# A change to a kernel

A Trainium2 kernel in Tile. Each change is traced through the code before it is run; then its result is given, and at the end why.

## The inputs

From the reference program:

~~~python
D_MODEL = 1024
BATCH = 1
SEQ = 1024
DEPTH = 2
DEC_BATCH = 1
DEC_SEQ = 64
PAST_LEN = 2048
CHUNK = 64
N_A = DEPTH // 2
N_B = DEPTH - N_A
EPS = 1e-6
D_INNER = 2 * D_MODEL
SSM_HEAD_DIM = 64
SSM_HEADS = D_INNER // SSM_HEAD_DIM
SSM_GROUPS = 4
HEADS_PER_GROUP = SSM_HEADS // SSM_GROUPS
SSM_STATE = 128
CONV_W = 4
CONV_DIM = D_INNER + 2 * SSM_GROUPS * SSM_STATE
IN_PROJ = D_INNER + CONV_DIM + SSM_HEADS
ATT_HEAD_DIM = 64
ATT_HEADS = D_MODEL // ATT_HEAD_DIM
ATT_DIM = ATT_HEADS * ATT_HEAD_DIM
BAND_CHUNKS = 8
BAND_PAST = BAND_CHUNKS * CHUNK
REL_CLIP = 256
FFN_HIDDEN = ((8 * D_MODEL + 3 * 256 - 1) // (3 * 256)) * 256
kernel_name = 'hybrid_ssd_chunkband_stream_step'
_drawn_inputs = setup_inputs
def setup_inputs(seed: int = 0) -> dict:
    key = jax.random.key(seed)
    ks = jax.random.split(key, 24)
    f32 = jnp.float32
    def nrm(k, shape, scale):
        return scale * jax.random.normal(k, shape, f32)
    cache_rows = min(BAND_PAST, PAST_LEN)
    dt0 = jnp.exp(jax.random.uniform(ks[10], (N_A, SSM_HEADS), f32, math.log(1e-3), math.log(1e-1)))
    dt_bias = dt0 + jnp.log(-jnp.expm1(-dt0))
    A_log = jnp.log(jax.random.uniform(ks[11], (N_A, SSM_HEADS), f32, 1.0, 16.0))
    return {
        'x_prompt': nrm(ks[0], (BATCH, SEQ, D_MODEL), 1.0),
        'x_sample': nrm(ks[1], (DEC_BATCH, DEC_SEQ, D_MODEL), 1.0),
        'state_ssm': nrm(ks[2], (N_A, DEC_BATCH, SSM_HEADS, SSM_HEAD_DIM, SSM_STATE), 0.5),
        'state_conv': nrm(ks[3], (N_A, DEC_BATCH, CONV_W - 1, CONV_DIM), 1.0),
        'cache_k': nrm(ks[4], (DEC_BATCH, cache_rows, ATT_HEADS, ATT_HEAD_DIM), 1.0),
        'cache_v': nrm(ks[5], (DEC_BATCH, cache_rows, ATT_HEADS, ATT_HEAD_DIM), 1.0),
        'norm_w': 1.0 + nrm(ks[6], (DEPTH, 4, D_MODEL), 0.05),
        'ssm_w_in': nrm(ks[7], (N_A, D_MODEL, IN_PROJ), D_MODEL ** -0.5),
        'ssm_conv_w': nrm(ks[8], (N_A, CONV_W, CONV_DIM), CONV_W ** -0.5),
        'ssm_conv_b': nrm(ks[9], (N_A, CONV_DIM), 0.02),
        'ssm_dt_bias': dt_bias,
        'ssm_A_log': A_log,
        'ssm_D': 1.0 + nrm(ks[12], (N_A, SSM_HEADS), 0.1),
        'ssm_norm_w': 1.0 + nrm(ks[13], (N_A, D_INNER), 0.05),
        'ssm_w_out': nrm(ks[14], (N_A, D_INNER, D_MODEL), D_INNER ** -0.5),
        'kv_norm_w': 1.0 + nrm(ks[15], (D_MODEL,), 0.05),
        'w_kv': nrm(ks[16], (D_MODEL, 2 * ATT_DIM), D_MODEL ** -0.5),
        'attn_w_q': nrm(ks[17], (N_B, D_MODEL, ATT_DIM), D_MODEL ** -0.5),
        'attn_rel_bias': nrm(ks[18], (N_B, ATT_HEADS, 2 * REL_CLIP + 1), 0.3),
        'attn_w_o': nrm(ks[19], (N_B, ATT_DIM, D_MODEL), ATT_DIM ** -0.5),
        'ffn_w_in': nrm(ks[20], (DEPTH, D_MODEL, 2 * FFN_HIDDEN), D_MODEL ** -0.5),
        'ffn_w_out': nrm(ks[21], (DEPTH, FFN_HIDDEN, D_MODEL), FFN_HIDDEN ** -0.5),
    }
def setup_inputs(seed=0):
    import zlib
    import numpy as np
    out = dict(_drawn_inputs(seed))
    spreads = {}
    factors = {}
    for name, (base, spread) in spreads.items():
        noise = np.random.default_rng([zlib.crc32(name.encode()), seed]).standard_normal(out[name].shape)
        drawn = base * np.exp(spread * noise) if base else spread * noise
        out[name] = __import__('jax').numpy.asarray(drawn.astype(out[name].dtype))
    for name, factor in factors.items():
        out[name] = (out[name] * factor).astype(out[name].dtype)
    return out
~~~

## The kernel

This version passes the check below. Parts that the changes do not touch are left out, as marked.

~~~python
from contextlib import ExitStack
import concourse.bass as bass
import concourse.tile as tile
from concourse import mybir
from concourse.masks import make_identity
from concourse._compat import with_exitstack
F32 = mybir.dt.float32
F32R = mybir.dt.float32r
I32 = mybir.dt.int32
AF = mybir.ActivationFunctionType
ALU = mybir.AluOpType
PSUM = bass.MemoryType.PSUM
DRAM = bass.MemoryType.DRAM
P = 128
D = 1024
KD = D // P
# ... lines 17 to 19 left out
SL = [(0, 384), (384, 384), (768, 320)]
# ... lines 21 to 30 left out
WIN = 640
# ... lines 32 to 44 left out
EP_W, ER_W, EQ_W = ((1.5, 9.4, 12.0, 1.5), (4.0, 9.4, 12.0, 0.0)), (4.0, 8.9, 8.9, 4.0), (5.0, 8.0)
# ... lines 46 to 49 left out
RWP = 3000, 0, 0
KBUF = 5
RAWB, HLB, SGB = 2, 3, 5
NR, NRX = 16, 13
PGS = (0,), (1,), (2,), (3,), (4,), (5,)
NB0 = 6
HF = FT // 2
ORD = [i + HF * e for i in range(HF) for e in range(2)]
# ... lines 58 to 63 stand in the diff
WCH = ((6, 5), (0, 6))
BIG, TOP = 1e30, 3e38
NACC = 3
RL, RP = 0.274060676, (-5.145514965, 10.804858208, -11.997578621, 8.987062454)
LP = (
    0.9999999952872192, -0.49999902422775894, 0.33329962416592135, -0.24954133655590638, 0.19675939255794184,
    -0.15305592567202259, 0.1060365487830191, -0.05695953421233773, 0.01985146233978301, -0.003244025172564292,
)
# ... lines 72 to 79 left out
def nwc(layer, i):
    return C_NW + (layer * 4 + i) * 8
class Stream:
# ... lines 83 to 87 left out
    def _step(self, task):
        try:
            got = next(task[2])
        except StopIteration:
            self.tasks.remove(task)
# ... lines 93 to 97 left out
    def pump(self):
        moved = True
        while moved:
            moved = False
            for task in list(self.tasks):
                if task[0] <= self.t and (task[1] is None or task[1]()):
# ... lines 104 to 108 left out
    def wait_for(self, cond):
        for _ in range(4000):
            if cond():
                return
            self.t += 0.25
            self.pump()
        raise RuntimeError("side tasks are stuck")
    def flush(self):
        self.wait_for(lambda: not self.tasks)
class Ring:
    def __init__(self, pool, tag, bufs, shape, dtype=F32):
        self.pool, self.tag, self.bufs, self.shape, self.dtype = pool, tag, bufs, shape, dtype
        self.live = 0
    def free(self, n=1):
        return self.live + n <= self.bufs
    def get(self):
        assert self.free(), self.tag
        self.live += 1
        return self.pool.tile(self.shape, self.dtype, tag=self.tag, bufs=self.bufs, name=self.tag)
    def put(self, n=1):
        self.live -= n
        assert self.live >= 0, self.tag
def take(*rings):
    for r in rings:
        if r.free():
            return r.get(), r
    raise AssertionError("no tile is free")
class Cells:
# ... lines 137 to 145 left out
    def get(self):
        if not self.left():
            for rm in self.rings:
                r = rm[0]
                if rm[1] and r.free():
                    rm[1] -= 1
                    self.cur = dict(t=r.get(), ring=rm, left=r.shape[1] // self.n, live=0, all=r.shape[1] // self.n)
                    break
            else:
                raise AssertionError("no cell is free")
        c = self.cur
        i = c["all"] - c["left"]
        c["left"] -= 1
        c["live"] += 1
        return c["t"][:, i * self.n:(i + 1) * self.n], c
    def put(self, cell):
        c = cell[1]
        c["live"] -= 1
        if c["live"] == 0 and (c["left"] == 0 or c is self.cur):
            if c is self.cur:
                self.cur = None
            c["ring"][0].put()
            c["ring"][1] += 1
class Lent:
    def __init__(self, ring):
        self.ring, self.cap, self.live = ring, 0, 0
    def free(self):
        return self.live < self.cap and self.ring.free()
    def get(self):
        self.live += 1
        return self.ring.get()
    def put(self):
        self.live -= 1
        self.ring.put()
class Pairs:
    def __init__(self, ring):
        self.ring, self.cap, self.live = ring, 0, 0
    def free(self):
        return self.live < self.cap and self.ring.free(2)
    def get(self):
        self.live += 1
        return [self.ring.get().bitcast(F32R) for _ in range(2)]
    def put(self):
        self.live -= 1
        self.ring.put(2)
class Weights:
    def __init__(self, nc, raw, hl, half, tt):
        self.nc, self.raw, self.hl, self.half, self.tt = nc, raw, hl, half, tt
        self.tc, self.pri, self.nsc = None, 0, 0
# ... lines 195 to 198 left out
        self.hx, self.used = Ring(None, "hx", 0, hl.shape, hl.dtype), []
    def plan(self, *items):
        for it in items:
            it = dict(it)
            it["raw"], it["of"] = [], []
            self.lq.append(it)
            self.sq.append(it)
    def load(self):
        it = self.lq[0]
        ring = next(r for r in self.raws if r.free())
        r = ring.get()
        it["of"].append(ring)
        self.loaded = self.nc.sync.dma_start(r[:, :it.get("n", 1024)], it["src"][len(it["raw"])])
        if self.behind is not None:
            self.tc.add_manual_dep(self.loaded.ins, self.behind.ins.name, ORDER, reason="place in the order")
        it["raw"].append(r)
        if len(it["raw"]) == len(it["src"]):
            self.lq.pop(0)
    def advance(self):
        moved = True
        while moved:
            moved = False
            while self.lq and any(r.free() for r in self.raws):
                self.load()
            if self.sq and len(self.sq[0]["raw"]) == len(self.sq[0]["src"]):
                it = self.sq[0]
                moved = self.plain(it) if len(it["src"]) == 1 else self.pair(it)
    def room(self):
        return any(r.free() for r in (self.hl, self.hx, self.hp))
    def plain(self, it):
# ... lines 229 to 231 left out
        if it.get("kscale") is not None:
# ... lines 233 to 236 left out
        self.ready.append(self.sq.pop(0))
        return True
    def pair(self, it):
        r0, r1 = it["raw"]
        b11, b21, b12, b22 = r0[:, :512], r0[:, 512:], r1[:, :512], r1[:, 512:]
        if "T" not in it:
            if not self.tt.free(2):
# ... lines 244 to 246 left out
            g(ta[:, 512:], b22, b12, op=ALU.subtract)
            g(tb[:, :512], b12, b11, op=ALU.subtract)
            return True
        ta, tb = it["T"]
        if "b22" not in it and self.half.free():
            self.part(it, "b22", self.half, b22, self.nc.gpsimd, it["pacc"] and it["src"][1][:, 512:])
            it["of"][1].put()
            return True
        if "r0" not in it:
            if not self.room():
                return False
            self.part(it, "r0", self.hl, r0)
            self.ready.append(it)
            return False
        if "sums" not in it:
            v = self.nc.vector.tensor_tensor
            with self.tc.high_priority(self.pri):
                v(ta[:, :512], ta[:, 512:], b11, op=ALU.add)
                v(tb[:, 512:], b21, ta[:, :512], op=ALU.subtract)
# ... lines 266 to 268 left out
        for key, src in (("ta", ta), ("tb", tb)):
            if key not in it:
                if not self.room():
                    return False
                self.part(it, key, self.hl, src)
# ... lines 274 to 277 left out
        self.sq.pop(0)
        return True
    def part(self, it, key, ring, v, eng=None, acc=None):
        if ring is not self.half:
            ring = next(r for r in (self.hl, self.hx, self.hp) if r.free())
            self.used.append(ring)
        t, n = ring.get(), v.shape[1]
        h, lo = (t[0][:, :n], t[1][:, :n]) if type(t) is list else (t[:, 0, :n], t[:, 1, :n])
        if it.get("acc"):
            acc = it["src"][0]
        if acc is not None and acc is not False:
            with self.tc.high_priority(self.pri):
                self.nc.scalar.copy(h, v)
                self.nc.scalar.activation(lo, h, AF.Copy, scale=-1.0)
            self.nc.gpsimd.dma_start(lo, acc, accum_op=ALU.add)
            it[key] = h, lo
            return
        with self.tc.high_priority(self.pri):
            self.nc.scalar.copy(h, v)
# ... lines 297 to 304 stand in the diff
        for k in range(KD):
            sl, c = slice(k * P, (k + 1) * P), it["kscale"][:, k:k + 1]
            with self.tc.high_priority((2500, 2000, 1600)[self.nsc] if self.nsc < 3 else 1200 if self.nsc < 9 else 0):
                self.nc.vector.scalar_tensor_tensor(t[:, 1, sl], r[:, sl], c, t[:, 0, sl], op0=ALU.mult, op1=ALU.subtract)
        self.nsc += 1
        it["w"] = t[:, 0, :], t[:, 1, :]
    def get(self):
# ... lines 312 to 319 stand in the diff
    (P1, "r0", 0, 0), (P6, "ta", 0, 1), (P2, "r0", 512, 2), (P7, "ta", 512, 5),
    (P5, "tb", 0, 3), (P4, "tb", 512, 6), (P3, "b22", 0, 4),
]
@with_exitstack
def hybrid_kernel(
    ctx: ExitStack, tc, xT, pc, pb, sconv, h0T, ckT, cv, rbrow,
    w_in, w_dt, w_so, w_kv, w_q, w_o, w_f1, w_f2,
    yT_o, hp_o, hs_o, cst_o, kT_o, vT_o,
):
    nc = tc.nc
    V, A, G, PE = nc.vector, nc.scalar, nc.gpsimd, nc.tensor
    ctx.enter_context(tc.manual_schedule(engines={mybir.EngineType.PE}))
    st = Stream()
    def pool(es, name, bufs=1, **kw):
        return es.enter_context(tc.tile_pool(reuse_waits="tile", name=name, bufs=bufs, **kw))
# ... lines 335 to 347 left out
    G.memset(ones, 1.0)
# ... lines 349 to 351 left out
    for _ in range(17):
        PE.matmul(idle[:, :P], ones, ones, start=True, stop=True)
    rst = cp.tile([P, NCH, NG], F32, name="rst")
    x1d = dr.tile([P, KD, T], F32, name="x1d")
    x2d = dr.tile([P, KD, T], F32, name="x2d")
    x3d = dr.tile([P, KD, T], F32, name="x3d")
    yd_ = dr.tile([P, XT, T], F32, name="yscr")
    ac_ = dr.tile([HEADS, NCH * P], F32, name="ascr")
    od_ = dr.tile([P, KD, T], F32, name="oscr")
# ... lines 361 to 364 left out
    R = Ring(rp, "r", NR, [P, 1152])
    RX = Ring(None, "rx", 0, [P, 1024])
    W = Weights(
        nc, Ring(wp, "raw", RAWB, [P, 1024]), Ring(wp, "hl", HLB, [P, 2, 1024], F32R),
        Ring(None, "half", 0, [P, 2, 512], F32R), Ring(None, "tt", 0, [P, 1024]),
    )
    W.tc, W.lent, W.hp = tc, Lent(RX), Pairs(RX)
# ... lines 372 to 388 left out
    def passes(ps, w, rhs, ks, n, parts=2, first=True, last=True):
# ... lines 390 to 392 left out
        for i, (kw, k) in enumerate(ks):
# ... lines 394 to 401 left out
    def unit(w, u, n, evac, parts=2, pl=None):
        ps_ = mm("mm") if pl is None else pl.tile([P, 512], F32, tag="mm", name="mmx")
        passes(ps_, w, lambda k: u[k], [(k, k) for k in range(KD)], n, parts=parts)
        evac(ps_)
        st.pump()
    def ssum_start(n):
        t = nsb.tile([P, 384], F32, tag="ssum", bufs=3, name="ssum")
        if n % P:
            G.memset(t[:, n:], 0.0)
        return t
    def add_sq(ssum, src, n, first, eng=None):
        if first:
            A.activation(ssum[:, :n], src, AF.Square)
        else:
            q = nsb.tile([P, 384], F32, tag="sq", bufs=2, name="sq")
            A.activation(q[:, :n], src, AF.Square)
            (eng or G).tensor_tensor(ssum[:, :n], ssum[:, :n], q[:, :n], op=ALU.add)
    def rstd(ssum, inv, r, nb, more=None):
        sp = ax("nst")
        if more is None:
            for i in range(nb):
                PE.transpose(sp[:, i * P:(i + 1) * P], ssum[:, i * P:(i + 1) * P], ident)
        else:
            for j, t in enumerate((ssum, more)):
# ... lines 426 to 428 left out
        with tc.high_priority(HIP):
# ... lines 430 to 445 left out
    def bcast(r, a, n, rb=None):
# ... lines 447 to 449 left out
        if rb is None:
            rb = nsb.tile([P, 384], F32, tag="rb", bufs=1, name="rb")
        A.activation(rb[:, :n], bp[:, a:a + n], AF.Copy, scale=RL)
        return rb[:, :n]
    def rb_steps(ssum, n, out, wait=None, rb=None, more=None):
# ... lines 455 to 461 left out
    def apply_split(src, rb, wcol, n, dh, dl, eng=0):
# ... lines 463 to 495 left out
        for half in range(2):
# ... lines 497 to 500 left out
    def build_y():
        for q, half in ((0, 0), (1, 0), (0, 1), (1, 1), (2, 0), (3, 0), (2, 1), (3, 1)):
# ... lines 503 to 505 left out
            for kh in range(2):
# ... lines 507 to 510 left out
                rb = bcast(rst[:, c0:c1, g], a, n)
# ... lines 512 to 521 left out
    def project(qs, uq, y, src, after=None, early=None, pl=None, begun=None):
# ... lines 523 to 533 left out
        for mg, gq, ws in groups:
            ws = ws or [W.get() for _ in mg]
            for q in gq:
                n = QS[q][1]
                st.wait_for(lambda: q in uq)
                for m, w_ in zip(mg, ws):
                    ym = y[q][m // 4][:, m % 4, :]
# ... lines 541 to 563 left out
    with ExitStack() as es:
        pyy = es.enter_context(tc.tile_pool(reuse_waits="tile", name="pyy", bufs=4, space=PSUM))
        sb1 = es.enter_context(tc.tile_pool(reuse_waits="tile", name="sb1", bufs=1))
        sb2 = es.enter_context(tc.tile_pool(reuse_waits="tile", name="sb2", bufs=2))
        U = sb1.tile([P, P], F32, name="U")
        G.memset(U, 1.0)
        G.affine_select(U, U, pattern=[[1, P]], compare_op=ALU.is_ge, fill=0.0, base=0, channel_multiplier=-1)
# ... lines 571 to 677 left out
        def group_task(g, s):
# ... lines 679 to 691 left out
            for i in range(3):
                sl = slice(i * P, (i + 1) * P)
# ... lines 694 to 705 left out
        held, ys = [], {}
# ... lines 707 to 858 left out
        xss, done = [], []
        ssg0 = sb2.tile([P, NCH * P], F32, tag="ssg", bufs=1, name="x0")
        tags = [[], [("bp", 4)] * 4 + [("y", 4)] * 3 + [("ea", 4)], [("ea", 4)] + [("CT", 5)] * 2 + [("xd", 3)] * 2]
        for s, (o, n) in enumerate(SL):
            xs = []
# ... lines 864 to 898 left out
        def start_norm(s, wait):
            n, xs = SL[s][1], xss[s]
# ... lines 901 to 918 left out
        ws = [W.get(), W.get()]
        ev = [evac_of(*f) for f in first]
        pend = {}
        def scale_dt(s):
            st.wait_for(lambda: s in done)
# ... lines 924 to 958 left out
        for grp in order:
            ws = [W.get() for _ in grp]
# ... lines 961 to 982 left out
        st.wait_for(lambda: 0 in uy[0] and R.free(4))
# ... lines 984 to 993 left out
    def op_build(ops, done, when=lambda: True):
# ... lines 995 to 1055 left out
    def chain(layer, q, y, ss, cw, xsrc, xout, cpre, done):
# ... lines 1057 to 1067 left out
        with tc.high_priority(CHP[layer][q // 2]):
            for h in range(2):
                for m in range(4):
                    ym = y[h][:, m, :]
# ... lines 1072 to 1078 left out
        for _, r in got:
# ... lines 1080 to 1083 left out
        for m in range(KD):
            ym = y[m // 4][:, m % 4, :]
# ... lines 1086 to 1088 left out
    def ffn_plan(layer):
        w1, w2 = w_f1[layer], w_f2[layer]
# ... lines 1091 to 1093 left out
        for p_, x, y, _ in PROD2[layer]:
# ... lines 1095 to 1104 left out
    def plain_pairs(ts, ops, px, tmp, put):
        n = ops.n
        first = ts == PGS[0]
        xs, ws = {}, {}
        for t_, i, q in [(t_, i, q) for t_ in ts for i, q in (((0, 0), (1, 0), (0, 1), (1, 1)) if first else ((0, 0), (0, 1), (1, 0), (1, 1)))]:
# ... lines 1110 to 1113 left out
            if i == 0:
                xs[t_, q] = tmp.tile([P, n], F32, tag=(("u3", "c22"), ("p1", "u2"))[t_ // 2 % 2][q] + f"{t_ % 2}", name="x")
# ... lines 1116 to 1126 left out
    def run_pair(t_, pr, bs, ends, ops, px, tmp, ey, put, hook, apart=False):
        tb = {b: {} for b in bs}
        for (p_, key, c0, i), b in [(x, b) for b in bs for x in PRODS] if apart else [(x, b) for x in PRODS for b in bs]:
# ... lines 1130 to 1136 left out
            st.wait_for(lambda: i in ops[b].hl)
# ... lines 1138 to 1182 left out
    def back(layer, start, cpost, xsrc, xmid, cpre, cpost2, xout, rb_out, done2):
        hd = hd_[layer]
        dn, ops, phase, hid = [], [Ops(0, layer), Ops(1, layer)], [0], {}
        with ExitStack() as es:
            px = pool(es, f"px{layer}", 4, space=PSUM)
            RX.pool, RX.bufs = pool(es, f"rx{layer}"), NRX
            wsm = wsm_[layer]
            kept, summed, stored = {}, set(), set()
            SUB, ADD = ALU.subtract, ALU.add
            def behind(x, last):
                if last is not None:
                    tc.add_manual_dep(x.ins, last.ins.name, ORDER, reason="place in the order")
            def load_sums(w):
# ... lines 1196 to 1198 left out
                w["job"] = g, c = jobs[n].pop(0)
                z = w["z"] = w["get"]()[:, :, :n]
                for e in range(2):
                    src = w_f2[layer][2 * g + e].rearrange("p (h k) -> p h k", h=2)
                    behind(nc.sync.dma_start(z[:, 2 * e:2 * e + 2, :], src[:, :, c:c + n]), W.loaded)
            def sum_weights(w, last):
                (g, c), z = w.pop("job"), w["z"]
# ... lines 1206 to 1210 left out
            def hook(p_, t_, last):
                if p_ in (P6, P2):
                    for f in due[:1] if p_ == P6 and len(due) > 1 and due[0][1] else due[:]:
                        due.remove(f)
                        f[0](last)
                elif p_ == P5 and len(ops[1].hl) == len(OPI):
                    if len(workers) < 2 and R.free():
                        r = R.get().rearrange("p (e n) -> p e n", e=4)
                        workers.insert(0, dict(get=lambda: r, n=288))
# ... lines 1220 to 1232 left out
            def put_hid(b, t_, second, x, wait=None):
# ... lines 1234 to 1240 left out
                if (t_ % 2, 1 - second) in got:
                    f = sum_two if t_ % 2 else sum_one
                    if wait is None:
# ... lines 1244 to 1264 left out
            def loader():
                def room(b, k):
                    n = ops[b].n
                    for r in (RX, R)[::1 - 2 * b]:
                        two = 2 * k * n > r.shape[1]
                        if r.free(1 + two + (LENT if r is RX and phase[0] > 1 else 0)):
                            return r, two
                    return None
                for j, (p_, _, _, bs) in enumerate(PROD2[layer]):
                    yield 0, 0, lambda: phase[0] > (j > 0)
                    y = ACT2[p_]
                    for b in bs:
                        for i, k in KGR:
                            yield 0, 0, lambda: room(b, k) and all((b, y, i + e) in stored for e in range(k))
                            (r, two), n = room(b, k), ops[b].n
                            t = [r.get() for _ in range(1 + two)]
                            h_, l_ = t[0][:, :k * n], t[1][:, :k * n] if two else t[0][:, k * n:2 * k * n]
                            with tc.high_priority(LDP):
                                nc.sync.dma_start(l_, hid_of(y, b, i, k))
                                A.copy(rr(h_), l_)
                                V.tensor_tensor(rr(l_), l_, rr(h_), op=ALU.subtract)
                            for e in range(k):
                                c = slice(e * n, e * n + n)
                                hid[p_, b, i + e] = rr(h_)[:, c], rr(l_)[:, c], (1 + two) * (e == k - 1), r
            def end_load(q):
                o, n = QS[q]
                xc = Cells(n, (R, 99)) if q == 3 or q == 0 else Cells(n, (RX, 99), (R, 99))
                yield 0, EP_W[layer][q] if q < 3 else 0, lambda: xc.room(KD)
                xs = [xc.get() for _ in range(KD)]
                for m in range(KD):
                    nc.sync.dma_start(xs[m][0], xmid[:, m, o:o + n])
# ... lines 1296 to 1304 stand in the diff
                steps = rb_steps(ss, n, out, ER_W[q], more=more)
                if more is not None:
                    xps = {}
                    def hold(ms):
                        for m in ms:
                            xps[m] = mm("xp") if m > 3 else px.tile([P, 512], F32, tag="mm", name="xp")
                            PE.matmul(xps[m][:, :n], ident, xs[m][0], start=True, stop=False)
                    got = next(steps)
# ... lines 1313 to 1316 left out
                    for m in range(KD):
                        ym = y[:, m, :]
                        V.scalar_tensor_tensor(ym, ym, col(cpost2 + m), out[0], op0=ALU.mult, op1=ALU.mult)
                        if m in xps:
                            PE.matmul(xps[m][:, :n], ident, ym, start=False, stop=True)
                            A.copy(ym, xps[m][:, :n])
                        else:
                            V.tensor_tensor(ym, ym, xs[m][0], op=ALU.add)
                        nc.sync.dma_start(xout[:, m, o:o + n], ym)
                    for c in xs:
                        xc.put(c)
                    return
                yield from steps
                for m in range(KD):
# ... lines 1331 to 1342 stand in the diff
                o, n = SL[s]
                yield 0, 0, lambda: ENDS[s][0] in ended and (s != 2 or ENDS[s][1] in ended) and UC.room(2 * KD)
                u_slice(s)
                tot = ssum_start(n)
                for q in ENDS[s]:
                    yield 0, 0, lambda: q in ended
                    a, b = max(o, QS[q][0]), min(o + n, sum(QS[q]))
                    y, c = yq[q][:, :, a - QS[q][0]:b - QS[q][0]], slice(a - o, b - o)
                    pri = ENS[s]
                    for m in range(KD):
                        uh, ul = u[s][m]
                        with tc.high_priority(pri):
                            A.copy(uh[:, c], y[:, m, :])
                            V.tensor_tensor(ul[:, c], y[:, m, :], uh[:, c], op=ALU.subtract)
# ... lines 1357 to 1359 left out
                    with tc.high_priority(pri):
# ... lines 1361 to 1365 left out
                yield from rb_steps(tot, n, [], (7.0, 8.9, 4.0)[s], rb_out[s])
                done2.append(("rb", s))
            with ExitStack() as e2:
                tmp = pool(e2, f"tm{layer}")
                tmp_.append(tmp)
                e3 = ExitStack()
                W.hx.pool, W.hx.bufs = pool(e3, f"hx{layer}"), 2
                shift(W.hx.pool)
                sgp = pool(e3, f"sg{layer}")
                stage[0] = lambda: sgp.tile([P, 384], F32, tag="sg", bufs=SGB, name="sg")
                W.advance()
                ops[0].yring, ops[1].yring = RX, R
                start(ops, px, lambda q, y, ss: st.spawn(chain(layer, q, y, ss, cpost, xsrc, xmid, cpre, dn)), dn)
                for ts in PGS:
                    if ts == PGS[1]:
                        W.hx.bufs = 0
                    elif ts == PGS[-1]:
                        assert W.hx.live == 0
                        e3.close()
                        ey = pool(e2, f"ey{layer}")
                        W.tt.pool, W.tt.bufs = pool(e2, f"tt{layer}"), 2
                        shift(W.tt.pool)
                        W.half.pool, W.half.bufs = W.tt.pool, 2
                        box.append(ey)
                        zp = pool(e2, f"z{layer}")
                        workers.append(dict(get=lambda: zp.tile([P, 4, 272], F32, tag="z", bufs=1, name="z"), n=272))
                        W.pri = HIP
                        W.advance()
# ... lines 1394 to 1403 left out
                W.tt.bufs = W.half.bufs = 0
# ... lines 1405 to 1411 left out
            xss, ended = {}, []
            yp = pool(yY, f"yY{layer}", side="right")
            yq = [yp.tile([P, KD, n], F32, tag=f"y{q}", name="y") for q, (_, n) in enumerate(QS)]
            ssq = [yp.tile([P, n], F32, tag=f"q{q}", name="ssq") for q, (_, n) in enumerate(QS[:2])]
            ssq += [ssum_start(n) for _, n in QS[2:]]
            more = [None]
            def gate2(p_, g, ps, b):
# ... lines 1419 to 1423 left out
                with tc.high_priority(HIP):
                    if p_ == P1:
                        A.copy(a, ps[:, :n])
                    elif p_ == P6:
                        add(b_, a)
                    elif p_ == P2:
                        add(a, a)
                    elif p_ == P7:
                        add(c, b_)
                    elif p_ == P5:
                        add(d, c)
                        add(b_, b_)
                    elif p_ == P4:
# ... lines 1437 to 1441 left out
                elif p_ == P5:
                    add_sq(ssq[q1], d, n, g == 0)
                elif p_ == P4:
                    add_sq(ssq[q1], c, n, False)
                elif p_ == P3 and b and g == 3 and rb_out is None:
                    more[0] = ssum_start(n)
                    A.activation(more[0][:, :n], b_, AF.Square)
                elif p_ == P3:
                    add_sq(ssq[q0], b_, n, False)
            for p_, _, _, bs in PROD2[layer]:
                for g in range(4):
                    if 1 in bs and p_ == P3:
                        if g == 3:
                            W.lent.cap = W.hp.cap = 0
                        elif g == 1 and rb_out is None:
# ... lines 1457 to 1480 left out
                if p_ in (P4, P3):
# ... lines 1482 to 1484 left out
                    if rb_out is not None:
# ... lines 1486 to 1490 left out
            if rb_out is None:
                st.flush()
    def start_ssd(ops, px, after, dn):
        st.wait_for(lambda: RX.free(4))
        for q in range(2):
            ops[0].y[q] = [v4(RX.get(), QS[q][1]) for _ in range(2)]
        project((0, 1), uy[1], ops[0].y, ya, lambda q, ss: after(q, ops[0].y[q], ss), pl=px)
        st.spawn(op_build(ops[0], dn, lambda: 3 in uy[1]))
        st.wait_for(lambda: 2 in uy[0] and R.free(4))
        for q in (2, 3):
            ops[1].y[q] = [v4(R.get(), QS[q][1]) for _ in range(2)]
# ... lines 1502 to 1504 left out
    ffn_plan(0)
    rbp = pool(ctx, "rbp", side="right")
    rba = [rbp.tile([P, 384], F32, tag=f"rbf{s}", name="rbf") for s in range(NSL)]
    done2 = []
    back(0, start_ssd, nwc(0, 1), xTv, x1d, nwc(0, 2), nwc(0, 3), x2d, rba, done2)
    NEG = -BIG
    H2 = slice(0, 64), slice(64, 128)
# ... lines 1512 to 1518 stand in the diff
        W.plan(*[dict(src=[w_o[m]]) for m in mg])
    ffn_plan(1)
    done = done2
    uo, part_o = {}, {}
    with ExitStack() as es:
        psS = es.enter_context(tc.tile_pool(reuse_waits="tile", name="psS", bufs=2, space=PSUM))
        sb2 = es.enter_context(tc.tile_pool(reuse_waits="tile", name="sba2", bufs=2))
        late = {}
# ... lines 1527 to 1533 stand in the diff
            nc.sync.dma_start(Cv, cv.rearrange("(c p) d -> p c d", p=P)[:, :, j * P:(j + 1) * P])
            Ck = []
            for e in range(2):
                cr = late["sb3"].tile([P, WIN], F32, tag="sc", bufs=4, name="cr")[:, :PAST]
                nc.sync.dma_start(cr[H2[e], :], ckT[j * P + 64 * e:j * P + 64 * e + 64, :])
                ch_ = late["sb1"].tile([P, PAST], F32R, tag=f"Ck{e}", name=f"Ck{e}")
                A.copy(ch_[H2[e], :], cr[H2[e], :])
                V.tensor_tensor(ch_[H2[1 - e], :], cr[H2[e], :], ch_[H2[e], :], op=ALU.subtract)
# ... lines 1542 to 1546 left out
        def load_bias(j):
            bias = []
            for e in range(2):
                bt = late["sb3"].tile([P, WIN], F32, tag="bias", bufs=3, name="bias")
                nc.sync.dma_start(bt, bass.AP(rbrow.tensor, (2 * j + e) * 768, [[1, P], [1, WIN]]))
                G.memset(bt[0:64, 0:64], NEG)
                G.memset(bt[64:128, 576:640], NEG)
                bias.append(bt)
            kqv[j]["bias"] = bias
        def evk(j):
            d = kqv[j]
            def f(s, p_):
                n = SL[s][1]
                st.wait_for(lambda: ("rb", s) in done)
                kf = sb2.tile([P, 384], F32, tag="kqv", bufs=2, name="kf")
                with tc.high_priority(HIP):
                    V.tensor_tensor(kf[:, :n], p_[:, :n], rba[s][:, :n], op=ALU.mult)
                if not d["Kt"]:
                    d["Kt"] = [sb2.tile([P, 9 * P], F32R, tag=f"K{e}", bufs=2, name=f"K{e}") for e in range(2)]
                    for Kd in d["Kt"]:
                        G.memset(Kd[:, T:].bitcast(F32), 0.0)
                for e, Kd in enumerate(d["Kt"]):
                    hi, lo = Kd[H2[e], 384 * s:384 * s + n], Kd[H2[1 - e], 384 * s:384 * s + n]
                    A.copy(hi, kf[H2[e], :n])
                    V.tensor_tensor(lo, kf[H2[e], :n], hi, op=ALU.subtract)
                d["K"].add(s)
                if s:
# ... lines 1574 to 1584 stand in the diff
                qf = sb2.tile([P, 384], F32, tag="kqv", bufs=2, name="qf")
                with tc.high_priority(HIP):
                    V.scalar_tensor_tensor(qf[:, :n], p_[:, :n], 0.125, rba[s][:, :n], op0=ALU.mult, op1=ALU.mult)
                for e in range(2):
                    qh, ql = Q[e]
                    A.copy(qh[H2[e], :n], qf[H2[e], :n])
                    A.copy(qh[H2[1 - e], :n], qf[H2[e], :n])
                    V.tensor_tensor(ql[H2[e], :n], qf[H2[e], :n], qh[H2[e], :n], op=ALU.subtract)
# ... lines 1593 to 1597 left out
        def v_task(j, s, vt):
            Vn = kqv[j]["V"][s] = sb2.tile([P, 3, P], F32, tag="Vn", bufs=KBUF, name="Vn")
# ... lines 1600 to 1605 left out
        def evv(j):
            def f(s, p_):
                o, n = SL[s]
                st.wait_for(lambda: ("rb", s) in done)
                vt = sb2.tile([P, 384], F32, tag="kqv", bufs=2, name="vt")
                with tc.high_priority(HIP):
# ... lines 1612 to 1614 left out
                if s == 2:
                    G.memset(vt[:, n:], 0.0)
# ... lines 1617 to 1619 left out
        state = dict(score=(0, -1), out=(0, -1))
        def att_task(j, b):
            d = kqv[j]
            seqn = j * NCH + b
            s, i = divmod(b, 3)
            yield 0, 0, lambda: (
                late and cur["A"] == seqn and cur["B"] >= seqn - 1 and st.t >= cur["t"] and s in d["K"] and s in d["Q"] and (b < 8 or "Ck" in d)
            )
            L = CHL[b]
            if b < 8:
                k0 = max(0, b - 4)
                w_ = P * (b + 1 - k0)
                half = w_ if w_ <= 512 else w_ // 2
                parts = [(c_ // half, d["Kt"], k0 * P + c_, half) for c_ in range(0, w_, half)]
            else:
                k0, w_, half = 0, WIN, 512
                parts = [(0, d["Ck"], 0, 512), (1, d["Kt"], 8 * P, P)]
            nkt = w_ // P
            sts = []
            for e in range(2):
                sp = psS.tile([P, 2, 512], F32, tag="S", name="S")
                qs = slice(i * P, (i + 1) * P)
                qh, ql = d["Q"][s][e]
# ... lines 1643 to 1651 left out
                with tc.high_priority(ATP):
                    for pi, (f0, f1) in enumerate([(0, half)] + ([(half, w_)] if half < w_ else [])):
                        V.tensor_tensor_reduce(
                            out=sc[:, f0:f1], in0=sp[:, pi, :f1 - f0], in1=brev[:, f0:f1],
                            scale=-1.0, scalar=low, op0=ALU.add, op1=ALU.min, accum_out=mx[:, pi:pi + 1],
                        )
                        low = mx[:, pi:pi + 1]
                    A.activation(sc[:, :w_], sc[:, :w_], AF.Exp, bias=low, scale=-1.0, accum_out=mx[:, 3:4])
# ... lines 1660 to 1669 left out
            for e in range(2):
# ... lines 1671 to 1675 left out
                cpf = A.copy if e else V.tensor_copy
                with tc.high_priority(ATP):
# ... lines 1678 to 1687 left out
        held = []
        def values(blocks):
            cost = 0
            while blocks:
                j, s, i, L, nkt, w_, k0, PTs = blocks.pop(0)
                d = kqv[j]
# ... lines 1694 to 1696 left out
                for kt in range(nkt):
                    for e in range(2):
                        if 3 * s + i < 8:
                            vs = d["V"][(k0 + kt) // 3][:, (k0 + kt) % 3, 64 * e:64 * e + 64]
                        elif kt < 4:
# ... lines 1702 to 1708 left out
                if i == 2:
                    o, n = SL[s]
                    ot = late["sb1"].tile([P, 384], F32, tag=f"o7{s}" if j == 7 and s < 2 else "ot", name="ot")
                    with tc.high_priority(HIP if j == 7 else 0):
                        A.copy(ot[:, :n], po[:, :n])
# ... lines 1714 to 1720 left out
        cur = dict(A=0, B=0, C=0, t=0)
# ... lines 1722 to 1727 left out
        def build_o():
            for q, (o, n) in enumerate(QS):
                got = []
                of = ((0,), (0, 1), (1, 2), (2,))[q]
                for kh in range(2):
                    nk = 4 - (kh and q < 2)
                    yield 0, 0, lambda: R.free(3) and all((j, s) in att_done for j in range(4 * kh, 4 * kh + nk) for s in of)
                    f, h, l_ = v4(R.get(), n), rr(v4(R.get(), n)), rr(v4(R.get(), n))
                    nc.sync.dma_start(f[:, :nk], od_[:, 4 * kh:4 * kh + nk, o:o + n])
                    A.copy(h[:, :nk], f[:, :nk])
                    V.tensor_tensor(l_[:, :nk], f[:, :nk], h[:, :nk], op=ALU.subtract)
                    R.put()
                    got += [(h[:, k, :], l_[:, k, :]) for k in range(4)]
                if nk == 3:
                    part_o[q] = got
                    yield 0, 0, lambda: all((7, s) in att_done for s in of)
                    for s in of:
                        a, b = max(o, SL[s][0]), min(o + n, SL[s][0] + SL[s][1])
                        src = last_o[s][:, a - SL[s][0]:b - SL[s][0]]
                        with tc.high_priority(HIP):
                            A.copy(h[:, 3, a - o:b - o], src)
                            V.tensor_tensor(l_[:, 3, a - o:b - o], src, h[:, 3, a - o:b - o], op=ALU.subtract)
                    yield 0, 2.5 if q < 2 else 0
                uo[q] = got
        def units(w, j, ev_, slices):
            for s in slices:
# ... lines 1754 to 1768 stand in the diff
            late[nm_] = es.enter_context(tc.tile_pool(reuse_waits="tile", name="sba" + nm_, bufs=bf))
        load_bias(0)
        load_side(0)
        wv = W.get()
        n2, kv2 = SL[2][1], []
        for w in (wk, wv):
            ps = mm("mm")
            passes(ps, w, lambda k: u[2][k], [(k, k) for k in range(KD)], n2, parts=4)
            kv2.append(ps)
            done.append("k2")
            st.pump()
        st.wait_for(lambda: ("rb", 2) in done)
        for ps, e in zip(kv2, (evk, evv)):
# ... lines 1782 to 1784 left out
        wv = W.get()
        units(wv, 1, evv, (0, 1))
        st.wait_for(lambda: cur["A"] >= 3)
        units(wq, 0, evq, (2,))
        W.put()
        for j in range(1, 8):
# ... lines 1791 to 1793 left out
            ws = [W.get(), W.get() if j > 1 else wv, W.get()]
            evs = [evk, evv, evq]
# ... lines 1796 to 1799 left out
            while left:
                st.wait_for(lambda: any(can(*x) for x in left))
                seen, now = set(), None
# ... lines 1803 to 1807 left out
                if now is None:
                    now = left[0]
                    st.wait_for(lambda: can(*now))
                left.remove(now)
# ... lines 1812 to 1814 left out
                units(ws[i], j, evs[i], (s,))
# ... lines 1816 to 1821 left out
        st.wait_for(lambda: 0 in part_o and R.free(2))
        y0 = [v4(R.get(), QS[0][1]) for _ in range(2)]
        n0, begun = QS[0][1], {}
        for mg in MGS[:2]:
            wo = [W.get() for _ in mg]
            for m, w in zip(mg, wo):
                if m < 2:
                    begun[m] = mm("mm")
                    passes(begun[m], w, lambda k: part_o[0][k], [(k, k) for k in range(KD - 1)], n0, parts=4, last=False)
# ... lines 1831 to 1834 left out
                    for m_ in range(2):
                        passes(begun[m_], wo[m_], lambda k: uo[0][k], [(KD - 1, KD - 1)], n0, first=False)
                        A.copy(y0[0][:, m_, :], begun[m_][:, :n0])
# ... lines 1838 to 1840 left out
                unit(w, uo[0], n0, lambda p_: A.copy(y0[m // 4][:, m % 4, :], p_[:, :n0]), parts=4)
                if mg is MGS[0]:
# ... lines 1843 to 1845 left out
        for m, w in list(zip(MGS[1], wo))[:2]:
            begun[1, m] = mm("mm")
            passes(begun[1, m], w, lambda k: part_o[1][k], [(k, k) for k in range(KD - 1)], QS[1][1], parts=4, last=False)
            st.pump()
        st.wait_for(lambda: cur["C"] == 8 * NCH and 1 in uo)
    yY = ExitStack()
    def start_att(ops, px, after, dn):
        st.wait_for(lambda: RX.free(4))
        y = ops[0].y
        for q in range(2):
            y[q] = [v4(RX.get(), QS[q][1]) for _ in range(2)]
        G.tensor_copy(y[0][0], y0[0])
        G.tensor_copy(y[0][1][:, :2, :], y0[1][:, :2, :])
# ... lines 1859 to 1861 left out
        st.wait_for(lambda: 2 in uo and R.free(4))
        y = ops[1].y
        for q in (2, 3):
            y[q] = [v4(R.get(), QS[q][1]) for _ in range(2)]
# ... lines 1866 to 1942 left out
~~~

## The check

Each version is built for the chip and then run in the instruction-level simulator with its race detector on. The run must end, and the outputs must be finite and agree with the reference within bounds. A version can fail by a data race, a semaphore race, a deadlock, NaN or inf, wrong values, a read of memory that it has not written, or a refusal by the build. The simulator fills memory that was never written with NaN and refuses most reads of bytes that still belong to an earlier tile. Tile gives a tile its slot at its first write; tiles of one tag take their slots in the order in which the code first writes them, while other ready work may be reordered; a deadlock over slots is found when the kernel is built.

## Change 1, to the kernel above

~~~diff
--- before.py
+++ after.py
@@ -58,6 +58,8 @@
 KGR = (6, 2), (8, 2), (10, 1), (4, 2), (0, 2), (2, 2)
 KORD = [i + e for i, k in KGR for e in range(k)]
 LENT = 3
+NSC = 5
+AQ_W = 8.0
 HPC = 1, 0
 SUM_P = 2.0
 FO, SO = (0, 800), (256, 512)
@@ -297,8 +299,19 @@
             (eng or self.eng or self.nc.vector).tensor_tensor(lo, v, h, op=ALU.subtract)
         it[key] = h, lo
     def scaled(self, it, r):
-        self.used.append(self.hl)
-        t = self.hl.get()
+        ring = self.hl if self.hl.free() else self.hx
+        self.used.append(ring)
+        t = ring.get()
+        if self.nsc < NSC:
+            with self.tc.high_priority((2500, 2000, 1600)[self.nsc] if self.nsc < 3 else 1200):
+                for k in range(KD):
+                    sl = slice(k * P, (k + 1) * P)
+                    self.nc.scalar.activation(r[:, sl], r[:, sl], AF.Copy, scale=it["kscale"][:, k:k + 1])
+                self.nc.scalar.copy(t[:, 0, :], r)
+                self.nc.vector.tensor_tensor(t[:, 1, :], r, t[:, 0, :], op=ALU.subtract)
+            self.nsc += 1
+            it["w"] = t[:, 0, :], t[:, 1, :]
+            return
         for k in range(KD):
             sl, c = slice(k * P, (k + 1) * P), it["kscale"][:, k:k + 1]
             self.nc.scalar.activation(t[:, 0, sl], r[:, sl], AF.Copy, scale=c)
@@ -312,8 +325,10 @@
         self.advance()
         assert self.ready, "no room for the next weights"
         return self.ready.pop(0)
-    def put(self, half=False):
-        (self.half if half else self.used.pop(0)).put()
+    def put(self, half=False, ring=None):
+        if ring:
+            self.used.remove(ring)
+        (self.half if half else ring or self.used.pop(0)).put()
         self.advance()
 P1, P2, P3, P4, P5, P6, P7 = range(7)
 PRODS = [
@@ -1296,9 +1311,12 @@
                 xss[q] = xs, xc
             def end(q, y, ss, more=None):
                 o, n = QS[q]
-                if q not in xss:
+                adds = rb_out is not None and q in (1, 2)
+                if adds:
+                    yield 0, EP_W[layer][q]
+                elif q not in xss:
                     yield from end_load(q)
-                xs, xc = xss.pop(q)
+                xs, xc = xss.pop(q) if not adds else ([], None)
                 out = []
                 if q == 3 and more is None:
                     yield 0, EP_W[layer][3]
@@ -1331,12 +1349,20 @@
                     ym = y[:, m, :]
                     with tc.high_priority(ENP[q]):
                         V.scalar_tensor_tensor(ym, ym, col(cpost2 + m), out[0], op0=ALU.mult, op1=ALU.mult)
-                        V.tensor_tensor(ym, ym, xs[m][0], op=ALU.add)
-                        if m % 2:
+                        if adds:
+                            if m % 4 == 3:
+                                y4 = y[:, m - 3:m + 1, :]
+                                G.dma_start(y4, xmid[:, m - 3:m + 1, o:o + n], accum_op=ALU.add)
+                                nc.sync.dma_start(xout[:, m - 3:m + 1, o:o + n], y4)
+                        else:
+                            V.tensor_tensor(ym, ym, xs[m][0], op=ALU.add)
+                        if m % 2 and not adds:
                             nc.sync.dma_start(xout[:, m - 1:m + 1, o:o + n], y[:, m - 1:m + 1, :])
                     yield 0, ES[q]
                 for c in xs:
                     xc.put(c)
+                if adds:
+                    yield 0, AQ_W
                 ended.append(q)
             ENDS = (1, 0), (1, 2), (2, 3)
             def end_slice(s):
@@ -1512,7 +1538,7 @@
     W_K, W_Q, W_V = (
         [dict(src=[w[a + j]], kscale=c) for j in range(8)] for w, a, c in ((w_kv, 0, kvw), (w_q, 0, qw), (w_kv, 8, kvw))
     )
-    W.plan(W_V[0], W_K[0], W_K[1], W_Q[0], W_V[0], W_V[1], W_K[1], W_Q[1])
+    W.plan(W_V[0], W_K[0], W_Q[0], W_K[1], W_V[0], W_V[1], W_K[1], W_Q[1])
     for j in range(2, 8):
         W.plan(W_K[j], W_V[j], W_Q[j])
     for mg in MGS[:2] + MGS[:1] + MGS[2:] + MGS:
@@ -1527,7 +1553,7 @@
         kqv = {}
         pos = {}
         def load_pair(j):
-            kqv[j] = dict(K=set(), Kt=[], Q={}, V={})
+            kqv[j] = dict(K=set(), Kt=[], Q={}, Qt={}, V={})
         def load_side(j):
             d = kqv[j]
             Cv = late["sb1"].tile([P, 4, P], F32, tag="Cv", name="Cv")
@@ -1574,11 +1600,13 @@
                     a_, b_, c_ = (128, 384, 0) if s == 1 else (0, 320, 256)
                     nc.sync.dma_start(kT_o[j * P:(j + 1) * P, c_:c_ + b_ - a_], kf[:, a_:b_])
             return f
+        def q_tiles():
+            return [[sb2.tile([P, 384], F32R, tag=f"Q{x}{e}", bufs=2, name=f"Q{x}{e}") for x in "hl"] for e in range(2)]
         def evq(j):
             def f(s, p_):
                 n = SL[s][1]
-                Q = [[sb2.tile([P, 384], F32R, tag=f"Q{x}{e}", bufs=2, name=f"Q{x}{e}") for x in "hl"] for e in range(2)]
-                kqv[j]["Q"][s] = Q
+                st.wait_for(lambda: ("rb", s) in done)
+                Q = kqv[j]["Q"][s] = kqv[j]["Qt"].pop(s, None) or q_tiles()
                 if s == 2:
                     for q_ in Q[0] + Q[1]:
                         G.memset(q_[:, n:].bitcast(F32), 0.0)
@@ -1754,15 +1782,20 @@
                 unit(w, u[s], SL[s][1], lambda p_: ev_(j)(s, p_), parts=4)
         load_pair(0)
         load_pair(1)
-        wv, wk, w1 = (W.get() for _ in range(3))
-        for s in (1, 0):
-            st.wait_for(lambda: s in done)
-            for w, j, e in ((wv, 0, evv), (wk, 0, evk), (w1, 1, evk)):
-                units(w, j, e, (s,))
-                if s == 0 and w is not wk:
-                    W.put()
-        wq = W.get()
-        units(wq, 0, evq, (0, 1))
+        with ExitStack() as e0:
+            W.hx.pool, W.hx.bufs = pool(e0, "hxa"), 1
+            W.advance()
+            ws = [W.get() for _ in range(4)]
+            kqv[0]["Qt"] = {s: q_tiles() for s in range(2)}
+            for s in (1, 0):
+                st.wait_for(lambda: s in done)
+                for i, (w, j, e) in enumerate(zip(ws, (0, 0, 0, 1), (evv, evk, evq, evk))):
+                    units(w, j, e, (s,))
+                    if s == 0 and i in (0, 3):
+                        W.put(ring=W.hl if i == 0 else W.hx)
+            W.hx.bufs = 0
+            wk, wq = ws[1:3]
+            ws = w = None
         st.wait_for(lambda: 2 in done)
         yY.close()
         for nm_, bf in (("sb1", 1), ("sb3", 3)):
~~~

### Trace

1. The diff, in order.
 - Constants `NSC = 5` and `AQ_W = 8.0`.
 - `scaled` may take a tile from `hx`. Its first five calls scale the raw tile in place, then copy hi and subtract lo.
 - `put` gains `ring=`.
 - `end` adds the residual for q 1 and 2 of layer 0 by an accumulating DMA into `y`, four m at a time, and delays `ended`.
 - The plan becomes V0, K0, Q0, K1, V0, V1, K1, Q1.
 - `kqv` gains `Qt`; `evq` waits for `("rb", s)` and uses tiles made by `q_tiles`.
 - The opening of attention fetches four weights, with a one-slot `hx` ring in pool "hxa" that closes before `yY.close()` and the "sba" pools.

2. In-place scaling. `self.nc.scalar.activation(r[:, sl], r[:, sl], AF.Copy, scale=...)` runs eight [128,128] slices for k = 0..7, covering columns 0 to 1023. Input and output are identical regions, and scale is a [128,1] operand, which ScalarE accepts. `copy(t[:, 0, :], r)` then rounds hi to F32R and VectorE writes lo. All 1024 columns of both halves are written. Tile draws the RAW edges, so the arithmetic is sound.

3. Residual by DMA. `G.dma_start(y4, xmid[:, m - 3:m + 1, o:o + n], accum_op=ALU.add)` fires at m = 3 and m = 7. The four `ym` slices were written by the vector ops before it. Accumulation is on GpSimd, where the Trainium skill (DMA: Bandwidth & Descriptors) places it. That page warns that an accumulate beside another access of the same bytes loses writes. The only neighbours are the earlier vector writes and the later `sync` store of `y4`, and both overlap the same tile, so Tile orders them. fp32 to fp32 is no cast. `xmid` was stored by chain for these columns, and the removed `end_load` read the same DRAM tile.

4. Is `xss.pop(q)` skipped consistently? `xs, xc = ... ([], None)` leaves the final `for c in xs` empty. The one visible early-load branch carries `rb_out is None`, which is layer 1, where `adds` is false. `end_slice` still waits for `q in ended`. The removed cells only free space.

5. Q tiles. `q_tiles()` is called for s = 0 and s = 1 before either is written, while s = 1 is written first. Each tag has `bufs=2`, and a slot comes at first write, so both fit. Slice 2 finds no entry in `Qt` and makes new tiles, as before. The evac reads `rba[s]` only after `("rb", s)`.

6. Ring accounting for the four gets. After the first FFN the three `hl` slots can hold V0, K0 and Q0; the old code also held three at once. With `W.hx.bufs = 1`, `W.advance()` places K1: `self.hl.free()` is false, so `ring = self.hx`. `used` is [hl, hl, hl, hx]. Lines 229 to 231 of `plain` are left out. The fourth get can succeed only if they admit an item when only `hx` is free, as `room()` does; otherwise `assert self.ready` stops the build. The two raw tiles then hold the second V0 and V1, because `advance` loads while a raw is free.

7. Puts in slice s = 0. At i = 0, `W.put(ring=W.hl)` drops `hl.live` from 3 to 2. `advance` sends the second V0 to `hl`, giving live 3 again, and loads K1 into the freed raw. V1 waits, because `hx.live` is 1 of 1.
 At i = 3, `W.put(ring=W.hx)` makes `hx.live` 0 and then calls `self.advance()`. `W.hx.bufs` is still 1, since `W.hx.bufs = 0` stands after the loop. `sq[0]` is V1 with its raw loaded, and `room()` is true. `scaled` finds `hl` full and does `ring = self.hx`. V1's 8 KiB per partition therefore land in pool "hxa".

8. Is V1 finished before "hxa" closes? No: it sits in `ready`. The next get after the pool closes returns the second V0. A later `wv = W.get()` returns V1, and `units(wv, 1, evv, (0, 1))` multiplies by it. That is after `yY.close()`, after the "sba" pools open and after `load_bias(0)` and `load_side(0)`. The older use of `hx` was guarded by `W.hx.bufs = 0` long before and by `assert W.hx.live == 0`; nothing like that stands here. `ws = w = None` drops K1 only.

9. What follows. The pools opened next can reuse the bytes of "hxa". A tile's release depends on all its accessors, so a new tile over V1's 8 KiB waits for V1's matmuls. TensorE's order is manual. Attention tasks become eligible once `late` is filled, and `units` and the kv2 loop call `st.pump()` before V1's matmuls. Score blocks of pair 0 write `sc` and read bias, and their transposed probabilities may be issued on PE before V1's matmuls. If such a block needs a tile on V1's bytes, PE waits for that tile, the tile waits for V1's release, and V1 waits behind PE's queue. Which sb1 or sb3 tag lies on those bytes cannot be seen.
 If the release were instead fixed at pool close, Cv or Ck writes would overwrite V1 and the matmul would read another tile's bytes.

10. Remaining places. Later puts pop [hl, hl, hl, hx] in order, so the counts stay non-negative. The reordered plan agrees with gets of V0, K0, Q0, K1, then V0 and V1. The waiting work left to `scaled` for V1 has `nsc` = 5 and takes the old path, which is legal.

11. Weighing. The arithmetic, the accumulating DMA and the Q tiles hold. V1 entering a pool that closes before V1 is read follows from the printed ring code. It is expected to appear first as a cycle over slots found by the build. A read of another tile's bytes is the second possibility. A pass remains possible if no early block needs that space.

Verdict before the run: it deadlocks (chance of passing: 31 in 100).

### Result

The version deadlocked.

~~~text
DeadlockException: Deadlock detected!
Tile K0_20615 (needed by I-20617, InstMemset from kernel.py::1593) is waiting for a slot of tag 'K0' (without tag= or offset=, a tile's tag is its name) of pool 'sba2' (bufs=2); all of that tag's slots are held by K0_19202, K0_19354.
Tile K1_20616 (needed by I-20618, InstMemset from kernel.py::1593) is waiting for a slot of tag 'K1' (without tag= or offset=, a tile's tag is its name) of pool 'sba2' (bufs=2); all of that tag's slots are held by K1_19203, K1_19355.
Tile bias_19976 (needed by I-19977, InstDMACopy from kernel.py::1577) is waiting for a slot of tag 'bias' (without tag= or offset=, a tile's tag is its name) of pool 'sbasb3' (bufs=3); all of that tag's slots are held by bias_19572, bias_19576, bias_19972.
Tile Qh0_19935 (needed by I-19939, InstMemset from kernel.py::1612) is waiting for a slot of tag 'Qh0' (without tag= or offset=, a tile's tag is its name) of pool 'sba2' (bufs=2); all of that tag's slots are held by Qh0_19036, Qh0_19040.
Tile Ql0_19936 (needed by I-19940, InstMemset from kernel.py::1612) is waiting for a slot of tag 'Ql0' (without tag= or offset=, a tile's tag is its name) of pool 'sba2' (bufs=2); all of that tag's slots are held by Ql0_19037, Ql0_19041.
Tile Qh1_19937 (needed by I-19941, InstMemset from kernel.py::1612) is waiting for a slot of tag 'Qh1' (without tag= or offset=, a tile's tag is its name) of pool 'sba2' (bufs=2); all of that tag's slots are held by Qh1_19038, Qh1_19042.
Tile Ql1_19938 (needed by I-19942, InstMemset from kernel.py::1612) is waiting for a slot of tag 'Ql1' (without tag= or offset=, a tile's tag is its name) of pool 'sba2' (bufs=2); all of that tag's slots are held by Ql1_19039, Ql1_19043.
Tile sc_19653 (needed by I-19655, InstCustomDveAnt from kernel.py::1682) is waiting for a slot of tag 'sc' (without tag= or offset=, a tile's tag is its name) of pool 'sbasb3' (bufs=4); all of that tag's slots are held by cr_19582, cr_19587, sc_19608, sc_19617.
[cut]
~~~

## Trying a fix

Steps 7 to 9 found it: V1 enters "hxa". Likely Ck waits there, so cr_19582 and cr_19587 keep their `sc` slots, sc_19653 waits, and V1's matmuls stand behind that score block. The message is cut. The repair must shut `hx` before `W.put(ring=W.hx)` advances.

~~~diff
--- before.py
+++ after.py
@@ -1787,4 +1787,5 @@
             W.advance()
             ws = [W.get() for _ in range(4)]
+            W.hx.bufs = 0
             kqv[0]["Qt"] = {s: q_tiles() for s in range(2)}
             for s in (1, 0):
@@ -1794,5 +1795,4 @@
                     if s == 0 and i in (0, 3):
                         W.put(ring=W.hl if i == 0 else W.hx)
-            W.hx.bufs = 0
             wk, wq = ws[1:3]
             ws = w = None
~~~

K1 already holds its `hx` tile after the fourth get; with `bufs` at 0 nothing follows it. The put still brings `hx.live` from 1 to 0. `hl` holds K0, Q0 and the second V0, as before the change, and V1 takes an `hl` slot after later puts, likely in left-out lines. The risk is a second fault hidden behind the deadlock, in the accumulating DMAs or the early Q tiles; it seems the smaller chance. Chance of passing: 80 in 100.

The patched version passed the check.

The run confirms that closing `hx` to new tiles before its last put removes the deadlock; the patched version was not run on a chip. It does not confirm which tile waited on V1's bytes: Ck, and the place of V1's matmuls behind the score block, rest on unseen placement and left-out lines. The patch cures the fault and keeps K1's extra slot. It gives up only V1's early place there.

## Why change 1 failed

A tile taken from a pool that is about to close keeps its bytes until its last reader, so whatever is placed there next waits for that reader. If TensorE's manual order puts work that needs the newcomer first, the build finds a cycle. `put` can start such a tile, because it ends in `self.advance()`. Before the change `scaled` took only `hl` tiles and no "hxa" existed.

On a chip. The build stops while the instructions are being ordered, so no program exists and nothing reaches a chip.

The trace in hindsight. Steps 7 to 9 decided it.

One detail of step 8 is false: "`ws = w = None` drops K1 only". The list `ws` still held V0 too, so both go; that does not bear on V1. Step 3's "The only neighbours" leaves out the reads of `yq[q]` in `end_slice`, which come after `q in ended`; Tile orders those after the accumulate too.

Step 6 left the room test of `plain` to unseen lines; the build passed that point, so the fourth get succeeded. Step 9 could not name the tile on V1's bytes, and neither the message nor the passing run settles it. Its alternative, a read of another tile's bytes, did not occur.

To carry over. When a ring's pool is about to close, check whether any put or fetch before the close can still place a tile in it that is read later. If work that needs the freed bytes may be ordered before that read, set the ring's capacity to zero once the last intended tile is placed.
